# A change to a kernel

A Trainium2 kernel in raw Bass. Each change is traced through the code before it is run; then its result is given, and at the end why.

## The inputs

From the reference program:

~~~python
D_MODEL = 4096
BATCH = 1
SEQ = 256
DEPTH = 2
HEAD_DIM = 128
GRID_W = 64
Q_BLOCK = 128
NORM_EPS = 1e-6
NEG_INF = -1e30
A_HEADS = 16
A_KV_HEADS = 4
ROPE_THETA = 10000.0
B_HEADS = 16
NA_ROWS_MAX = 8
NA_COLS = 16
C_HEADS = 32
C_KV_HEADS = 8
C_WINDOW = 128
A_Q = A_HEADS * HEAD_DIM
A_KV = A_KV_HEADS * HEAD_DIM
B_W = B_HEADS * HEAD_DIM
AB_WIDTH = A_Q + B_W
AB_IN = A_Q + 2 * A_KV + 3 * B_W + AB_WIDTH
C_Q = C_HEADS * HEAD_DIM
C_KV = C_KV_HEADS * HEAD_DIM
C_IN = C_Q + 2 * C_KV + C_Q
N_EVEN = (DEPTH + 1) // 2
N_ODD = DEPTH // 2
kernel_name = "hybrid_gqa_natten_swa_gated_encoder"
_drawn_inputs = setup_inputs
def setup_inputs(seed: int = 0) -> dict:
    key = jax.random.key(seed)
    ks = jax.random.split(key, 12)
    f32 = jnp.float32
    x = jax.random.normal(ks[0], (BATCH, SEQ, D_MODEL), f32)
    norm_w = 1.0 + 0.02 * jax.random.normal(ks[1], (DEPTH, D_MODEL), f32)
    w_in_ab = jax.random.normal(ks[2], (N_EVEN, D_MODEL, AB_IN), f32) * D_MODEL ** -0.5
    w_out_ab = jax.random.normal(ks[3], (N_EVEN, AB_WIDTH, D_MODEL), f32) * AB_WIDTH ** -0.5
    q_norm_a = 1.0 + 0.02 * jax.random.normal(ks[4], (N_EVEN, HEAD_DIM), f32)
    k_norm_a = 1.0 + 0.02 * jax.random.normal(ks[5], (N_EVEN, HEAD_DIM), f32)
    rpb_b = 0.1 * jax.random.normal(ks[6], (N_EVEN, B_HEADS, 2 * NA_ROWS_MAX - 1, 2 * NA_COLS - 1), f32)
    w_in_c = jax.random.normal(ks[7], (N_ODD, D_MODEL, C_IN), f32) * D_MODEL ** -0.5
    w_out_c = jax.random.normal(ks[8], (N_ODD, C_Q, D_MODEL), f32) * C_Q ** -0.5
    sink_c = 0.5 * jax.random.normal(ks[9], (N_ODD, C_HEADS), f32)
    final_norm_w = 1.0 + 0.02 * jax.random.normal(ks[10], (D_MODEL,), f32)
    return {"x": x, "norm_w": norm_w, "w_in_ab": w_in_ab, "w_out_ab": w_out_ab,
            "q_norm_a": q_norm_a, "k_norm_a": k_norm_a, "rpb_b": rpb_b,
            "w_in_c": w_in_c, "w_out_c": w_out_c, "sink_c": sink_c,
            "final_norm_w": final_norm_w}
def setup_inputs(seed=0):
    import zlib
    import numpy as np
    out = dict(_drawn_inputs(seed))
    spreads = {}
    factors = {'norm_w': 8.0,
     'q_norm_a': 8.0,
     'k_norm_a': 8.0,
     'rpb_b': 7.11,
     'sink_c': 5.417,
     'final_norm_w': 2.852}
    for name, (base, spread) in spreads.items():
        noise = np.random.default_rng([zlib.crc32(name.encode()), seed]).standard_normal(out[name].shape)
        drawn = base * np.exp(spread * noise) if base else spread * noise
        out[name] = __import__('jax').numpy.asarray(drawn.astype(out[name].dtype))
    for name, factor in factors.items():
        out[name] = (out[name] * factor).astype(out[name].dtype)
    return out
~~~

## The kernel

This version passes the check below. Parts that the changes do not touch are left out, as marked.

~~~python
from contextlib import ExitStack
import numpy as np
import concourse.bass as bass
from concourse import mybir
ALU = mybir.AluOpType
ACT = mybir.ActivationFunctionType
AX_X = mybir.AxisListType.X
F32 = mybir.dt.float32
F32R = mybir.dt.float32r
P = 128
SEQ = 256
TT = SEQ // P
DM = 4096
KC = DM // P
HD = 128
GRP = 512
HB = GRP // HD
EPS = 1e-6
SCALE = float(HD) ** -0.5
# ... lines 20 to 29 left out
B_Q = A_V + A_KV_HEADS * HD
B_K = B_Q + B_HEADS * HD
# ... lines 32 to 37 left out
NB = KC
# ... lines 39 to 45 left out
XT_PIECES = ((0, 1), (1, 2), (2, 4), (4, 6), (6, 8), (8, 12), (12, 16), (16, 20), (20, 24), (24, 28), (28, KC))
XT_AT = {0: (5,), 2: (6,), 4: (7,), 6: (8,), 8: (9,), 10: (10,)}
# ... lines 48 to 59 stand in the diff
def head_at(p, b, offset):
    i, rest = divmod(b - offset - HEAD_STEP[p.side], HEAD_GAP)
    return i if rest == 0 and 0 <= i < HB else None
class Pair:
# ... lines 64 to 70 stand in the diff
        self.x0 = self.x00 + self.x_step * i
        if self.batch0 is not None:
            self.batch = self.batch0 + i
# ... lines 74 to 76 left out
def plan():
# ... lines 78 to 80 left out
    qk = lambda j: ((B_Q + g * j, g), (B_K + g * j, g))
# ... lines 82 to 115 left out
PLAN = plan()
ATTN_PAIRS = {p.batch0: p for _, pairs in PLAN for p in pairs if p.batch0 is not None}
H_FIRST_X = next(p.x00 for _, pairs in PLAN for p in pairs if p.side == "h")
X1_FIRST = next(p.n0 for _, pairs in PLAN for p in pairs if p.out == "x1")
X2_FIRST = next(p.n0 for _, pairs in PLAN for p in pairs if p.out == "x2")
PAIRS_ALL = sum(rounds * len(pairs) for rounds, pairs in PLAN)
def walk(eng, body):
    for rounds, pairs in PLAN:
# ... lines 124 to 126 left out
        else:
            with eng.Fori(0, rounds) as i:
                for p in pairs:
# ... lines 130 to 143 stand in the diff
    return p.n * NB + b + AHEAD, (b + AHEAD) % RING
def maxima_after(kind, h):
    return 2 * (h + 1) if kind in "AB" else 3 * (h + 1) - 32
# ... lines 147 to 158 stand in the diff
        base = (nc.sbuf_base - arena_bytes + 31) // 32 * 32
        top = [base]
        def place(name, shape, dt, at=None):
            size = int(np.prod(shape[1:])) * 4
            where = top[0] if at is None else at
            if at is None:
                top[0] += (size + 31) // 32 * 32
                assert top[0] <= base + arena_bytes - 32, (name, top[0] - base)
            return nc.alloc_sbuf_tensor_at(name, shape, dt, offset=where), where
        h_hi, h_at = place("h_hi", [P, KC, SEQ], F32R)
        h_lo, _ = place("h_lo", [P, KC, SEQ], F32R)
        y_hi, y_at = place("y_hi", [P, KC, SEQ], F32R)
        y_lo, _ = place("y_lo", [P, KC, SEQ], F32R)
        raw, _ = place("raw", [P, RING, 2, GRP], F32)
        w_hi, _ = place("w_hi", [P, RING, 2, GRP], F32R)
# ... lines 174 to 193 stand in the diff
        slope, _ = place("slope", [P, C_HEADS], F32)
        sq_cols, _ = place("sq_cols", [P, TT, 8], F32)
        sq_sum, _ = place("sq_sum", [P, TT], F32)
        sq_part, _ = place("sq_part", [P, TT], F32)
        var, _ = place("var", [P, TT * HB], F32)
        minus_half, _ = place("minus_half", [P, TT * HB], F32)
        rms, _ = place("rms", [P, TT], F32)
        head_rms, _ = place("head_rms", [P, TT * HB], F32)
        q_scale, _ = place("q_scale", [P, TT * HB], F32)
        neg_max, _ = place("neg_max", [P, TT], F32)
        exp_bias, _ = place("exp_bias", [P, TT], F32)
        sums, _ = place("sums", [P, TT], F32)
        sink_term, _ = place("sink_term", [P, TT], F32)
        total, _ = place("total", [P, TT], F32)
        inv_sum, _ = place("inv_sum", [P, TT], F32)
        warm, _ = place("warm", [P, 1], F32)
        xT, _ = place("xT", [P, KC, SEQ], F32, at=y_at)
        x_in, _ = place("x_in", [P, TT, DM], F32, at=y_at + KC * SEQ * 4)
        spin, _ = place("spin", [P, GRP], F32R, at=p_at)
# ... lines 213 to 238 stand in the diff
        fin_loaded = sem("fin_loaded")
# ... lines 240 to 244 left out
        drained = [sem("drained0"), sem("drained1")]
# ... lines 246 to 254 left out
        minus_half_set = sem("minus_half_set")
# ... lines 256 to 274 stand in the diff
        y_split = sem("y_split")
# ... lines 276 to 278 left out
        x2_steps = sem("x2_steps")
# ... lines 280 to 285 stand in the diff
            def load_x(k):
                cols = slice(k * GRP, (k + 1) * GRP)
                sp.dma_start(x_in[:, :, cols], x_rows[:, :, cols]).then_inc(x_loaded[k], 16)
            def load_xT(k):
                first, last_k = XT_PIECES[k]
                sp.dma_start(xT[:, first:last_k], x_cols[:, first:last_k]).then_inc(xT_loaded[k], 16)
# ... lines 292 to 294 left out
            def load_tables():
                for k, src in enumerate((cos_c, sin_c, cos_c, sin_c)):
                    sp.dma_start(table[:, k], src).then_inc(tables_loaded, 16)
                sp.dma_start(norm_bc[:, 0], q_norm.partition_broadcast(P)).then_inc(tables_loaded, 16)
                sp.dma_start(norm_bc[:, 1], k_norm.partition_broadcast(P)).then_inc(tables_loaded, 16)
                sp.dma_start(sink[:], sinks.partition_broadcast(P)).then_inc(tables_loaded, 16)
# ... lines 301 to 312 stand in the diff
                    if isinstance(p.n, int) and p.n * NB + b < RING:
                        pass
                    else:
                        sp.wait_ge(lo_ready, p.n * NB + b - RING + 1)
                    col, step = p.cols[g]
                    src = w[c * 2 * P:(c + 1) * 2 * P, bass.ds(col + step * p.i, GRP)]
# ... lines 319 to 321 left out
                    if p.n0 == 0:
                        if b in (1, 2, 3):
# ... lines 324 to 337 stand in the diff
                            sp.wait_ge(drained[k], 2 * p.n)
                            first = (p.x_batch0 + p.i) * 2 * GRP + k * GRP
                            sp.dma_start(x1_rows[:, :, bass.ds(first, GRP)], (za, zb)[k][:]) \
                                .then_inc(x1_stored[k], 16)
                        if b in (14, 18) and p.out == "x1":
# ... lines 343 to 360 stand in the diff
                        sp.dma_start(dist[:], neg_dist_c).then_inc(dist_loaded, 16)
                    if p.n0 == X2_FIRST and b >= 8 and b % 2 == 0:
                        if b == 8:
                            sp.wait_ge(block_done, X2_FIRST * NB)
                            sp.wait_ge(x1_stored[0], 16 * 4)
                            sp.wait_ge(x1_stored[1], 16 * 4)
                        m = (b - 8) // 2
                        if m < 4:
                            cols = slice(m * 2 * GRP, (m + 1) * 2 * GRP)
                            sp.dma_start(x_fin[:, :, cols], x1_rows[:, :, cols]).then_inc(fin_loaded, 16)
                        elif m < 8:
                            cols = slice((m - 4) * 2 * GRP, (m - 3) * 2 * GRP)
# ... lines 373 to 390 left out
        def _(act):
# ... lines 392 to 419 left out
            def drain(p, g, out, n):
                act.wait_ge(block_done, n * NB + (DONE0 if g == 0 else NB))
                for t in range(TT):
                    src, scale = proj[g][t], rms[:, t:t + 1]
# ... lines 424 to 434 left out
            act.wait_ge(raw_loaded[1], 16)
# ... lines 436 to 441 stand in the diff
                    if b == 0 and p.before not in (None, "x1", "x2"):
                        drain(p, 1, p.before, p.n - 1)
                    if b == DRAIN0 and p.out not in ("x1", "x2"):
                        if p.n0 == 0:
                            act.wait_ge(pow_done, 1)
                        if p.n0 == X1_FIRST + 4:
                            act.wait_ge(pow_done, 7)
                            act.wait_ge(x1_stored[0], 16 * 4)
# ... lines 450 to 466 stand in the diff
            def attend(p, b):
                i = head_at(p, b, TO_PROBS)
                if i is not None:
                    h = p.batch * HB + i
                    act.wait_ge(maxima, maxima_after(p.side, h))
                    for t in range(TT):
                        scale = {"A": q_scale[:, t * HB + i:t * HB + i + 1], "B": 1.0, "C": SCALE}[p.side]
                        last = nc.scalar.activation(probs[:, t], sc_ps[:, t], ACT.Exp, bias=exp_bias[:, t:t + 1],
                                                    scale=scale, accum_out=sums[:, t:t + 1])
                    if p.side == "C":
                        last = nc.scalar.activation(sink_term[:], exp_bias[:], ACT.Exp, bias=sink[:, bass.ds(h - 32, 1)])
                    last.then_inc(probs_ready, 1)
                if head_at(p, b, TO_PROBS) == 0 and p.side in ("A", "C"):
                    act.wait_ge(drained[1], 2 * p.n)
                    if p.batch0 > 0:
                        act.wait_ge(pv_done, p.batch * HB)
# ... lines 483 to 507 stand in the diff
            for first, last_col in OUT_PIECES:
                cols = slice(first, last_col)
                nc.scalar.activation(x_fin[:, 1, cols], x_fin[:, 1, cols], ACT.Copy, scale=rms[:, 1:2]) \
                    .then_inc(scaled_act, 1)
        @block.vector
        def _(dve):
# ... lines 514 to 577 left out
            def rope(b, cos, sin, k, for_k):
# ... lines 579 to 597 left out
                if b == 2:
# ... lines 599 to 611 left out
                    else:
                        nc.vector.tensor_scalar(q_scale[:], head_rms[:], SCALE, None, ALU.mult).then_inc(roped, 1)
            def attend(p, b):
                i = head_at(p, b, TO_PROBS)
                if i is not None:
                    h = p.batch * HB + i
# ... lines 618 to 628 stand in the diff
                        nc.vector.scalar_tensor_tensor(sc_ps[:], dist[:], slope[:, bass.ds(h - 32, 1)], sc_ps[:],
                                                       ALU.mult, ALU.add).then_inc(maxima, 1)
                        dve.wait_ge(maxima, m + 1)
                    dst = exp_bias if p.side == "B" else neg_max
                    nc.vector.tensor_reduce(dst[:], sc_ps[:], AX_X, ALU.max, negate=True).then_inc(maxima, 1)
                    if p.side == "A":
                        dve.wait_ge(maxima, m + 1)
                        scales = q_scale[:].rearrange("p (t h) -> p t h", t=TT)[:, :, i]
                        nc.vector.tensor_tensor(exp_bias[:], neg_max[:], scales, ALU.mult).then_inc(maxima, 1)
                    if p.side == "C":
                        dve.wait_ge(maxima, m + 2)
                        nc.vector.tensor_scalar(exp_bias[:], neg_max[:], SCALE, neg_sink[:, bass.ds(h - 32, 1)],
                                                ALU.mult, ALU.min).then_inc(maxima, 1)
# ... lines 642 to 652 stand in the diff
                    for t in range(TT):
# ... lines 654 to 675 stand in the diff
                for t in range(TT):
                    z = (za, zb)[g]
                    nc.vector.tensor_tensor(z[:, t], proj[g][t][:], z[:, t], ALU.add).then_inc(drained[g], 1)
# ... lines 679 to 689 left out
            def add_x2(p, g, n, groups):
# ... lines 691 to 704 left out
                nc.vector.tensor_tensor(sq_sum[:], sq_sum[:], sq_part[:], ALU.add).then_inc(x2_steps, 1)
                for t in range(TT):
# ... lines 707 to 712 stand in the diff
                            first_x(b + FIRST_AHEAD)
                        first_squares(b)
                    if b == 0 and p.before == "kv":
# ... lines 716 to 726 stand in the diff
                        add_x2(p, 1, p.n - 1, (p.n - 1 - X2_FIRST) * 2 + 1)
# ... lines 728 to 737 left out
                    if p.side == "A":
                        if b == 0:
                            dve.wait_ge(drained[0], 2 * p.n)
                        rope(b, cos_q, sin_q, p.batch + 1, False)
# ... lines 742 to 764 stand in the diff
                        attend(p, b)
            walk(dve, body)
            n, steps, cols = PAIRS_ALL - 1, 4 * 7, slice(7 * GRP, 8 * GRP)
            dve.wait_ge(x2_steps, steps)
# ... lines 769 to 789 left out
        def _(pe):
            def three_passes(dst, hi, lo, r_hi, r_lo, start, stop):
                nc.tensor.matmul(dst, hi, r_hi, start=start, stop=False)
                nc.tensor.matmul(dst, hi, r_lo, start=False, stop=False)
                return nc.tensor.matmul(dst, lo, r_hi, start=False, stop=stop)
# ... lines 795 to 811 left out
            def product(p, b):
                g, c = BLOCKS[b]
                hi, lo = (y_hi, y_lo) if p.w in ("out_ab", "out_c") else (h_hi, h_lo)
                slot = b % RING
                pe.wait_ge(lo_ready, p.n * NB + b + 1)
                if c == 0 and p.n0 > 0:
                    pe.wait_ge(drained[g], 2 * p.n)
# ... lines 819 to 825 stand in the diff
                by_tile = p.last and b == NB - 1
                for j, t in [(j, t) for t in range(TT) for j in range(2)] if by_tile else \
                        [(j, t) for j in range(2) for t in range(TT)]:
                    k = 2 * c + j
                    toks = slice(t * P, (t + 1) * P)
                    last = three_passes(proj[g][t][:], hi[:, k, toks], lo[:, k, toks], w_hi[:, slot, j],
                                        w_lo[:, slot, j], k == 0, k == KC - 1)
                    if by_tile and j == 1:
# ... lines 834 to 887 stand in the diff
                        cols, hi, lo = slice(0, HD), pick_hi, pick_lo
# ... lines 889 to 911 stand in the diff
                        first_block()
# ... lines 913 to 915 left out
def constants():
# ... lines 917 to 921 left out
    for h, coord in enumerate((pos // GRID_W, pos % GRID_W)):
        ang = coord.astype(np.float32)[:, None] * inv.astype(np.float32)[None, :]
        lo = h * half
# ... lines 925 to 927 left out
    tiles = lambda a: np.ascontiguousarray(a.reshape(TT, P, -1).transpose(1, 0, 2).astype(np.float32))
    dist = np.abs(pos[:, None] - pos[None, :])
# ... lines 930 to 936 stand in the diff
        "slopes_c": np.broadcast_to(slopes.astype(np.float32), (P, C_HEADS)).copy(),
# ... lines 938 to 977 left out
~~~

## The check

Each version is built for the chip and then run in the instruction-level simulator with its race detector on. The run must end, and the outputs must be finite and agree with the reference within bounds. A version can fail by a data race, a semaphore race, a deadlock, NaN or inf, wrong values, a read of memory that it has not written, or a refusal by the build. The simulator fills memory that was never written with NaN and refuses most reads of bytes that still belong to an earlier tile.

## Change 1, to the kernel above

~~~diff
--- before.py
+++ after.py
@@ -48,12 +48,16 @@
 X_AT = range(10, 26, 2)
 SQUARES_AT = range(13, 29, 2)
 SPINS = 9
-Q_ROUNDS = {"A": (5, 6), "C": (3, 4)}
-BQ_ROUNDS, BK_ROUNDS = (1, 2), (3, 4)
-HEAD_STEP = {"A": 7, "B": 5, "C": 5}
+QB = 32
+NQ = P // QB
+HEAD_X = 3 * TT
+TURN_X = TT * HB
+TURN_AT = {"k_norm": (3,), "A": (3,), "k": (0,), "C": (0,), "qk": (0, 3), "h": (0, 3)}
+SP_LEAD = 7
+FETCH_AFTER, SPLIT_AFTER = 2, 4
+HEAD_STEP = {"A": 8, "B": 5, "C": 5}
 HEAD_GAP = 5
-TO_PROBS, TO_PT, TO_GT, TO_PV, TO_Y, TO_REST = 1, 3, 4, 5, 6, 7
-H_STEPS = (2, 4, 6, 8)
+TO_PROBS, TO_TURN, TO_FETCH, TO_PT, TO_PV, TO_Y, TO_REST = 1, 2, 4, 5, 7, 7, 8
 FIRST_AHEAD = 2
 OUT_PIECES = ((0, GRP), (GRP, 2 * GRP), (2 * GRP, 4 * GRP), (4 * GRP, 6 * GRP), (6 * GRP, DM))
 DRAIN0 = DONE0
@@ -64,7 +68,7 @@
     def __init__(self, w, cols, out, side, before, batch=None, x_batch=None, v=None):
         self.w, self.cols, self.out, self.side, self.before = w, cols, out, side, before
         self.batch0, self.x_batch0, self.v0 = batch, x_batch, v
-        self.x_uses = {"none": 0, "k_norm": 2, "k": 2, "A": 2, "B": 0, "C": 2, "qk": 4, "h": 4}[side]
+        self.x_uses = {"none": 0, "k_norm": 1, "k": 1, "A": 1, "B": 0, "C": 1, "qk": 2, "h": 2}[side]
     def at(self, i):
         self.i = i
         self.n = self.n0 + self.n_step * i
@@ -130,14 +134,8 @@
                     body(p.at(i))
 def kv_head(p):
     return {"A": p.batch, "B": None, "C": p.batch - (8 if p.batch0 < 12 else 12)}[p.side]
-def rounds_at(p, b):
-    if p.side in ("A", "C", "k", "k_norm"):
-        to = "q" if p.side in "AC" else "k"
-        steps = Q_ROUNDS["A" if p.side in ("A", "k_norm") else "C"]
-        return [(n, to, n) for n, step in enumerate(steps) if step == b]
-    if p.side == "qk":
-        return [(n, "qk"[n // 2], n % 2) for n, step in enumerate(BQ_ROUNDS + BK_ROUNDS) if step == b]
-    return []
+def turns_at(p, b):
+    return [k for k, step in enumerate(TURN_AT.get(p.side, ())) if step == b]
 def ahead(p, b):
     if p.last and b + AHEAD >= NB:
         return None
@@ -147,12 +145,14 @@
 def inverses_after(kind, h):
     return h + 1 if kind in "AB" else 2 * (h + 1) - 32
 def build(nc, x, x_cols, w_in_ab, w_out_ab, w_in_c, w_out_c, norm_cols, q_norm, k_norm, final_w, bias_b, sinks,
-          ident_c, cos_c, sin_c, neg_dist_c, slopes_c, out):
+          cos_c, sin_c, neg_dist_c, slopes_c, out):
     weights = {"in_ab": w_in_ab, "out_ab": w_out_ab, "in_c": w_in_c, "out_c": w_out_c}
     x_rows = x.rearrange("(t p) n -> p t n", p=P)
     out_rows = out.rearrange("(t p) n -> p t n", p=P)
     x1_dram = nc.dram_tensor("x1_residual", [SEQ, DM], F32, kind="Internal").ap()
     x1_rows = x1_dram.rearrange("(t p) n -> p t n", p=P)
+    head_turn = nc.dram_tensor("head_turn", [NQ, QB, NQ, HEAD_X * QB], F32, kind="Internal").ap()
+    group_turn = nc.dram_tensor("group_turn", [NQ, QB, NQ, TURN_X * QB], F32, kind="Internal").ap()
     with ExitStack() as ctx:
         arena_bytes = (nc.sbuf_usable_end - nc.sbuf_base) // 32 * 32 - 32
         arena = ctx.enter_context(nc.sbuf_tensor("arena", [P, arena_bytes], mybir.dt.uint8))
@@ -174,20 +174,19 @@
         w_lo, _ = place("w_lo", [P, RING, 2, GRP], F32R)
         za, _ = place("za", [P, TT, GRP], F32)
         zb, _ = place("zb", [P, TT, GRP], F32)
-        qT_hi, q_at = place("qT_hi", [P, HB, SEQ], F32R)
-        qT_lo, _ = place("qT_lo", [P, HB, SEQ], F32R)
-        kT_hi, _ = place("kT_hi", [P, HB, SEQ], F32R)
-        kT_lo, _ = place("kT_lo", [P, HB, SEQ], F32R)
+        qT_hi, q_at = place("qT_hi", [P, TURN_X, P], F32R)
+        qT_lo, _ = place("qT_lo", [P, TURN_X, P], F32R)
+        kT_hi, k_at = place("kT_hi", [P, TURN_X, P], F32R)
+        kT_lo, k_lo_at = place("kT_lo", [P, TURN_X, P], F32R)
         v_hi, _ = place("v_hi", [P, TT, GRP], F32R)
         v_lo, _ = place("v_lo", [P, TT, GRP], F32R)
         pick_hi, _ = place("pick_hi", [P, TT, HD], F32R)
         pick_lo, _ = place("pick_lo", [P, TT, HD], F32R)
         probs, p_at = place("probs", [P, TT, SEQ], F32)
-        probsT_hi, _ = place("probsT_hi", [P, TT, SEQ], F32R)
-        probsT_lo, _ = place("probsT_lo", [P, TT, SEQ], F32R)
-        y, _ = place("y", [P, SEQ], F32)
         table, t_at = place("table", [P, 4, TT, HD], F32)
-        ident, _ = place("ident", [P, P], F32)
+        top[0] -= TT * HD * 4
+        headT_hi, headT_at = place("headT_hi", [P, NQ, HEAD_X, QB], F32R)
+        headT_lo, land_at = place("headT_lo", [P, NQ, HEAD_X, QB], F32R)
         norm_w, _ = place("norm_w", [P, 2, KC], F32)
         sink, _ = place("sink", [P, C_HEADS], F32)
         neg_sink, _ = place("neg_sink", [P, C_HEADS], F32)
@@ -213,26 +212,37 @@
         x_fin, _ = place("x_fin", [P, TT, DM], F32, at=h_at)
         fin_w, _ = place("fin_w", [P, DM], F32, at=h_at + TT * DM * 4)
         swap, _ = place("swap", [P, TT, GRP], F32, at=q_at)
+        head_stage, _ = place("head_stage", [P, NQ, HEAD_X, QB], F32, at=headT_at)
+        head_land, _ = place("head_land", [P, NQ, HEAD_X, QB], F32, at=land_at)
+        landing, _ = place("landing", [P, NQ, TURN_X, QB], F32, at=headT_at)
+        q_stage, _ = place("q_stage", [P, NQ, TURN_X, QB], F32, at=q_at)
+        k_stage, _ = place("k_stage", [P, NQ, TURN_X, QB], F32, at=k_at)
+        h_stage, _ = place("h_stage", [P, NQ, TURN_X, QB], F32, at=k_lo_at)
         norm_bc, _ = place("norm_bc", [P, 2, HD], F32, at=p_at)
-        bias, _ = place("bias", [P, 2, TT, SEQ], F32, at=t_at)
+        bias, _ = place("bias", [P, TT, SEQ], F32, at=t_at)
         dist, _ = place("dist", [P, TT, SEQ], F32, at=t_at)
         cos_q, sin_q, cos_k, sin_k = (table[:, k] for k in range(4))
         proj = [[ctx.enter_context(nc.psum_tensor(f"proj{g}{t}", [P, GRP], F32)) for t in range(TT)]
                 for g in range(2)]
         sc_ps = ctx.enter_context(nc.psum_tensor("sc_ps", [P, TT, SEQ], F32))
-        tr_ps = ctx.enter_context(nc.psum_tensor("tr_ps", [P, TT, SEQ], F32))
-        o_ps = ctx.enter_context(nc.psum_tensor("o_ps", [P, TT, SEQ], F32))
-        x_ps = ctx.enter_context(nc.psum_tensor("x_ps", [P, 2, SEQ], F32))
+        o_ps = ctx.enter_context(nc.psum_tensor("o_ps", [P, SEQ], F32))
+        flat = lambda tile: tile[:].rearrange("p a x r -> p (a x r)")
+        by_tokens = lambda ap: ap.rearrange("p q t r -> p t q r")
+        gateT = by_tokens(head_land[:, :, 2 * TT:])
+        q_of = lambda tile, i, t: tile[:, t * HB + i]
+        def k_of(tile, kv):
+            heads = tile[:].rearrange("p (t h) n -> p t h n", t=TT)
+            return heads[:, :, kv] if isinstance(kv, int) else \
+                heads[:, :, bass.ds(kv, 1)].rearrange("p t a n -> p t (a n)")
         def sem(name):
             return ctx.enter_context(nc.semaphore(name))
         x_loaded = [sem(f"x_loaded{k}") for k in range(DM // GRP)]
         xT_loaded = [sem(f"xT_loaded{k}") for k in range(len(XT_PIECES))]
         half_loaded = [sem("half_loaded0"), sem("half_loaded1")]
-        ident_loaded = sem("ident_loaded")
         norm_loaded = sem("norm_loaded")
         tables_loaded = sem("tables_loaded")
         raw_loaded = [sem(f"raw_loaded{k}") for k in range(RING)]
-        bias_loaded = [sem("bias_loaded0"), sem("bias_loaded1")]
+        bias_loaded = sem("bias_loaded")
         dist_loaded = sem("dist_loaded")
         res_loaded = [sem("res_loaded0"), sem("res_loaded1")]
         x1_stored = [sem("x1_stored0"), sem("x1_stored1")]
@@ -256,19 +266,21 @@
         var_ready = sem("var_ready")
         pow_done = sem("pow_done")
         roped = sem("roped")
-        x_filled = sem("x_filled")
+        turned = sem("turned")
+        turn_out = sem("turn_out")
+        turn_in = sem("turn_in")
         x_hi = sem("x_hi")
-        x_drained = sem("x_drained")
+        x_split = sem("x_split")
         scored = sem("scored")
         maxima = sem("maxima")
         probs_ready = sem("probs_ready")
         inverses = sem("inverses")
         gate_scaled = sem("gate_scaled")
-        pt_filled = sem("pt_filled")
+        head_turned = sem("head_turned")
+        head_out = sem("head_out")
+        head_in = sem("head_in")
         pt_hi_ready = sem("pt_hi_ready")
         pt_split = sem("pt_split")
-        gt_filled = sem("gt_filled")
-        gt_ready = sem("gt_ready")
         pv_done = sem("pv_done")
         y_made = sem("y_made")
         y_hi_ready = sem("y_hi_ready")
@@ -280,6 +292,12 @@
         scaled = sem("scaled")
         scaled_act = sem("scaled_act")
         TABLE_STEPS, ROPE_STEPS = 8, 9
+        def turn_tiles(p, k):
+            if p.side == "h":
+                return (za, zb)[k], (k_stage, h_stage)[k], None, None
+            if p.side in ("k_norm", "k") or k == 1:
+                return (za, zb)[k], k_stage, kT_hi, kT_lo
+            return za, q_stage, qT_hi, qT_lo
         block = ctx.enter_context(nc.Block())
         @block.sync
         def _(sp):
@@ -301,12 +319,22 @@
                 sp.dma_start(slope[:], slopes_c).then_inc(tables_loaded, 16)
             def load_bias(p, i):
                 head = (p.batch - 4) * HB + i
-                if p.batch0 == 4 and i < 2:
-                    sp.wait_ge(roped, 5 * ROPE_STEPS)
-                if not (p.batch0 == 4 and i < 2 and isinstance(p.i, int)):
-                    sp.wait_ge(maxima, maxima_after("B", p.batch * HB + i - 2))
+                sp.wait_ge(maxima, maxima_after("B", p.batch * HB + i - 1))
                 src = bias_b[bass.ds(head, 1)].rearrange("a (t p) k -> p (a t) k", p=P)
-                sp.dma_start(bias[:, i % 2], src).then_inc(bias_loaded[i % 2], 16)
+                sp.dma_start(bias[:], src).then_inc(bias_loaded, 16)
+            def put_turn(p, k):
+                sp.wait_ge(turned, p.x0 + k + 1)
+                _, stage, _, _ = turn_tiles(p, k)
+                for q in range(NQ):
+                    rows = slice(q * QB, (q + 1) * QB)
+                    sp.dma_start(group_turn[:, :, q].rearrange("j a n -> a j n"),
+                                 stage[rows].rearrange("p j x r -> p j (x r)")).then_inc(turn_out, 16)
+            def put_head(p, i):
+                sp.wait_ge(head_turned, p.batch * HB + i + 1)
+                for q in range(NQ):
+                    rows = slice(q * QB, (q + 1) * QB)
+                    sp.dma_start(head_turn[:, :, q].rearrange("j a n -> a j n"),
+                                 head_stage[rows].rearrange("p j x r -> p j (x r)")).then_inc(head_out, 16)
             def body(p):
                 w = weights[p.w]
                 for b, (g, c) in enumerate(BLOCKS):
@@ -324,14 +352,20 @@
                             load_xT(b + 1)
                         for k in XT_AT.get(b - 4, ()):
                             load_xT(k)
-                        if b == 5:
-                            sp.dma_start(ident[:], ident_c).then_inc(ident_loaded, 16)
                         if b in X_AT:
                             load_x((b - X_AT[0]) // 2)
                         if b == 17:
                             load_tables()
-                    if p.side == "B" and b in (2, 7, 12, 17):
-                        load_bias(p, (b - 2) // 5)
+                    if p.side == "B" and b in (8, 13, 18, 23):
+                        load_bias(p, (b - 8) // 5)
+                    for k in turns_at(p, b - SP_LEAD):
+                        put_turn(p, k)
+                    if p.side in ("A", "B", "C"):
+                        i = head_at(p, b, TO_TURN + SP_LEAD)
+                        if i is None and b == NB - 1 and p.side == "A":
+                            i = HB - 1
+                        if i is not None:
+                            put_head(p, i)
                     if p.side == "h" and p.batch0 is None:
                         if b in (8, 10):
                             k = (b - 8) // 2
@@ -343,18 +377,18 @@
                             k = (b - 14) // 4
                             if k == 0:
                                 sp.wait_ge(x1_stored[0], 16 * (p.n - X1_FIRST))
-                                sp.wait_ge(x_drained, p.x0 + 2)
+                                sp.wait_ge(x_split, p.x0 + 1)
                             else:
-                                sp.wait_ge(x_drained, p.x0 + 4)
+                                sp.wait_ge(x_split, p.x0 + 2)
                                 sp.wait_ge(x1_stored[1], 16 * (p.n - X1_FIRST))
                             sp.dma_start((za, zb)[k][:], x_rows[:, :, bass.ds(p.cols[k][0] + p.cols[k][1] * p.i, GRP)]) \
                                 .then_inc(res_loaded[k], 16)
-                    if p.n0 == X1_FIRST and b in (10, 28):
-                        k = (b - 10) // 18
+                    if p.n0 == X1_FIRST and b in (10, 30):
+                        k = (b - 10) // 20
                         if k == 0:
-                            sp.wait_ge(x_filled, p.x0)
+                            sp.wait_ge(turned, p.x0)
                         else:
-                            sp.wait_ge(gt_filled, 8 * HB)
+                            sp.wait_ge(head_turned, 8 * HB)
                         sp.dma_start((za, zb)[k][:], x_rows[:, :, k * GRP:(k + 1) * GRP]).then_inc(res_loaded[k], 16)
                     if p.side == "k" and p.batch0 is None and p.n0 == ATTN_PAIRS[8].n0 - 1 and b == 10:
                         sp.wait_ge(maxima, maxima_after("B", 2 * A_HEADS - 1))
@@ -436,6 +470,8 @@
             nc.scalar.activation(w_hi[:, 1], raw[:, 1], ACT.Copy).then_inc(hi_ready, 1)
             def body(p):
                 for b in range(NB):
+                    if p.side in ("A", "B", "C"):
+                        finish_y(p, b)
                     split_hi_at(p, b)
                     if p.n0 == 0 and b + FIRST_AHEAD < KC // 2:
                         first_x(b + FIRST_AHEAD)
@@ -450,17 +486,24 @@
                             act.wait_ge(x1_stored[1], 16 * 4)
                             act.wait_ge(summed, 4 * 4 + 1)
                         drain(p, 0, p.out, p.n)
-                    for k, dst, m in rounds_at(p, b):
-                        act.wait_ge(x_filled, p.x0 + k + 1)
-                        dst = {"q": qT_hi, "k": kT_hi}[dst]
-                        nc.scalar.activation(dst[:, 2 * m:2 * m + 2], x_ps[:], ACT.Copy).then_inc(x_hi, 1)
-                    if p.side == "h" and b in H_STEPS:
-                        m = H_STEPS.index(b)
-                        act.wait_ge(x_filled, p.x0 + m + 1)
-                        for j in range(2):
-                            k = (p.x_batch0 + p.i) * 8 + 2 * m + j
-                            last = nc.scalar.activation(h_hi[:, bass.ds(k, 1)].rearrange("p a n -> p (a n)"), x_ps[:, j],
-                                                        ACT.Copy, scale=norm_w[:, 1, bass.ds(k, 1)])
+                    for k in turns_at(p, b - FETCH_AFTER):
+                        act.wait_ge(turn_out, 16 * NQ * (p.x0 + k + 1))
+                        if k > 0:
+                            act.wait_ge(x_split, p.x0 + k)
+                        nc.scalar.dma_start(flat(landing), group_turn.rearrange("j a q n -> (j a) (q n)")) \
+                            .then_inc(turn_in, 16)
+                    for k in turns_at(p, b - SPLIT_AFTER):
+                        _, _, hi, _ = turn_tiles(p, k)
+                        act.wait_ge(turn_in, 16 * (p.x0 + k + 1))
+                        if p.side == "h":
+                            for m in range(HB):
+                                c = (p.x_batch0 + p.i) * 8 + k * HB + m
+                                last = nc.scalar.activation(
+                                    h_hi[:, bass.ds(c, 1)].rearrange("p a (t q r) -> p (a t) q r", t=TT, q=NQ),
+                                    by_tokens(landing[:, :, m::HB]), ACT.Copy, scale=norm_w[:, 1, bass.ds(c, 1)])
+                        else:
+                            last = nc.scalar.activation(hi[:].rearrange("p x (q r) -> p x q r", q=NQ),
+                                                        landing[:].rearrange("p q x r -> p x q r"), ACT.Copy)
                         last.then_inc(x_hi, 1)
                     if p.side in ("A", "B", "C"):
                         attend(p, b)
@@ -483,25 +526,28 @@
                     cols = bass.ds(kv_head(p) * HD, HD)
                     nc.scalar.activation(pick_hi[:], v_hi[:, :, cols].bitcast(F32), ACT.Copy).then_inc(v_picked, 1)
                     nc.scalar.activation(pick_lo[:], v_lo[:, :, cols].bitcast(F32), ACT.Copy).then_inc(v_picked, 1)
+                i = head_at(p, b, TO_FETCH)
+                if i is not None:
+                    h = p.batch * HB + i
+                    act.wait_ge(head_out, 16 * NQ * (h + 1))
+                    if p.batch0 > 0 or i > 0:
+                        act.wait_ge(y_split, h)
+                    nc.scalar.dma_start(flat(head_land), head_turn.rearrange("j a q n -> (j a) (q n)")) \
+                        .then_inc(head_in, 16)
                 i = head_at(p, b, TO_PT)
                 if i is not None:
                     h = p.batch * HB + i
-                    act.wait_ge(pt_filled, h + 1)
-                    nc.scalar.activation(probsT_hi[:], tr_ps[:], ACT.Copy).then_inc(pt_hi_ready, 1)
-                i = head_at(p, b, TO_GT)
-                if i is not None:
-                    h = p.batch * HB + i
-                    act.wait_ge(gt_filled, h + 1)
-                    if p.batch0 > 0 or i > 0:
-                        act.wait_ge(y_split, h)
-                    nc.scalar.activation(y[:], o_ps[:, 1], ACT.Copy).then_inc(gt_ready, 1)
-                i = head_at(p, b, TO_Y)
+                    act.wait_ge(head_in, 16 * (h + 1))
+                    nc.scalar.activation(headT_hi[:, :, :2 * TT], head_land[:, :, :2 * TT], ACT.Copy) \
+                        .then_inc(pt_hi_ready, 1)
+            def finish_y(p, b):
+                i = head_at(p, b, TO_REST)
                 if i is not None:
                     h = p.batch * HB + i
                     row = (p.batch - (8 if p.side == "C" else 0)) * HB + i
                     act.wait_ge(y_made, h + 1)
-                    nc.scalar.activation(y_hi[:, bass.ds(row, 1)].rearrange("p a n -> p (a n)"), y[:], ACT.Copy) \
-                        .then_inc(y_hi_ready, 1)
+                    nc.scalar.activation(y_hi[:, bass.ds(row, 1)].rearrange("p a (t q r) -> p (a t) q r", t=TT, q=NQ),
+                                         gateT, ACT.Copy).then_inc(y_hi_ready, 1)
             walk(act, body)
             act.wait_ge(pow_done, 8)
             act.wait_ge(x2_steps, 4 * 7 + 3)
@@ -618,11 +664,8 @@
                     m = maxima_after(p.side, h - 1)
                     dve.wait_ge(scored, h + 1)
                     if p.side == "B":
-                        if i < 2:
-                            dve.wait_ge(bias_loaded[i], 32 * (p.batch - 4) + 16)
-                        else:
-                            dve.wait_ge(bias_loaded[i - 2], 32 * (p.batch - 4) + 32)
-                        nc.vector.scalar_tensor_tensor(sc_ps[:], sc_ps[:], SCALE, bias[:, i % 2], ALU.mult, ALU.add) \
+                        dve.wait_ge(bias_loaded, 16 * ((p.batch - 4) * HB + i + 1))
+                        nc.vector.scalar_tensor_tensor(sc_ps[:], sc_ps[:], SCALE, bias[:], ALU.mult, ALU.add) \
                             .then_inc(maxima, 1)
                         dve.wait_ge(maxima, m + 1)
                     if p.side == "C":
@@ -642,11 +685,27 @@
                 i = head_at(p, b, TO_PT)
                 if i is not None:
                     h = p.batch * HB + i
+                    dve.wait_ge(pt_hi_ready, h + 1)
+                    nc.vector.tensor_tensor(headT_lo[:, :, :2 * TT], head_land[:, :, :2 * TT], headT_hi[:, :, :2 * TT].bitcast(F32),
+                                            ALU.subtract) \
+                        .then_inc(pt_split, 1)
+                i = head_at(p, b, TO_Y)
+                if i is not None:
+                    h = p.batch * HB + i
+                    dve.wait_ge(pv_done, h + 1)
+                    nc.vector.tensor_tensor(gateT,
+                                            o_ps[:].rearrange("p (t q r) -> p t q r", t=TT, q=NQ), gateT, ALU.mult) \
+                        .then_inc(y_made, 1)
+                i = head_at(p, b, TO_TURN)
+                if i is not None:
+                    h = p.batch * HB + i
                     dve.wait_ge(probs_ready, h + 1)
                     if p.side == "C":
                         nc.vector.tensor_tensor(total[:], sums[:], sink_term[:], ALU.add).then_inc(inverses, 1)
                         dve.wait_ge(inverses, inverses_after("C", h) - 1)
                     nc.vector.reciprocal(inv_sum[:], (total if p.side == "C" else sums)[:]).then_inc(inverses, 1)
+                    columns = head_stage[:].rearrange("p j x r -> p x j r")
+                    nc.vector.transpose(columns[:, :2 * TT], probs[:].rearrange("p t (k j r) -> p (t k) j r", k=TT, j=NQ))
                     dve.wait_ge(inverses, inverses_after(p.side, h))
                     if i == 0:
                         dve.wait_ge(drained[1], 2 * p.n)
@@ -654,22 +713,43 @@
                         z = zb[:, t, i * HD:(i + 1) * HD]
                         last = nc.vector.tensor_scalar(z, z, inv_sum[:, t:t + 1], None, ALU.mult)
                     last.then_inc(gate_scaled, 1)
-                    dve.wait_ge(pt_hi_ready, h + 1)
-                    nc.vector.tensor_tensor(probsT_lo[:], tr_ps[:], probsT_hi[:].bitcast(F32), ALU.subtract) \
-                        .then_inc(pt_split, 1)
+                    dve.wait_ge(gate_scaled, h + 1)
+                    nc.vector.transpose(columns[:, 2 * TT:], zb[:, :, i * HD:(i + 1) * HD].rearrange("p t (j r) -> p t j r", j=NQ)) \
+                        .then_inc(head_turned, 1)
+            def finish_y(p, b):
                 i = head_at(p, b, TO_REST)
                 if i is not None:
                     h = p.batch * HB + i
                     row = (p.batch - (8 if p.side == "C" else 0)) * HB + i
                     dve.wait_ge(y_hi_ready, h + 1)
-                    nc.vector.tensor_tensor(y_lo[:, bass.ds(row, 1)].rearrange("p a n -> p (a n)"), y[:],
-                                            y_hi[:, bass.ds(row, 1)].rearrange("p a n -> p (a n)").bitcast(F32),
-                                            ALU.subtract).then_inc(y_split, 1)
-                i = head_at(p, b, TO_Y)
-                if i is not None:
-                    h = p.batch * HB + i
-                    dve.wait_ge(pv_done, h + 1)
-                    nc.vector.tensor_tensor(y[:], o_ps[:, 0], y[:], ALU.mult).then_inc(y_made, 1)
+                    by_row = lambda tile: tile[:, bass.ds(row, 1)].rearrange("p a (t q r) -> p (a t) q r", t=TT, q=NQ)
+                    nc.vector.tensor_tensor(by_row(y_lo), gateT, by_row(y_hi).bitcast(F32), ALU.subtract) \
+                        .then_inc(y_split, 1)
+            def turn(p, k):
+                source, stage, _, _ = turn_tiles(p, k)
+                if p.side in ("A", "k_norm"):
+                    dve.wait_ge(roped, ROPE_STEPS * (1 if p.side == "k_norm" else p.batch + 2))
+                else:
+                    dve.wait_ge(drained[k], 2 * p.n)
+                nc.vector.transpose(stage[:].rearrange("p j x r -> p x j r"),
+                                    source[:].rearrange("p t (h j r) -> p (t h) j r", h=HB, j=NQ)).then_inc(turned, 1)
+            def split_turn(p, k):
+                _, _, hi, lo = turn_tiles(p, k)
+                dve.wait_ge(x_hi, p.x0 + k + 1)
+                if p.side == "h":
+                    for m in range(HB):
+                        c = (p.x_batch0 + p.i) * 8 + k * HB + m
+                        for t in range(TT):
+                            chunk = lambda tile: tile[:, bass.ds(c, 1), t * P:(t + 1) * P] \
+                                .rearrange("p a (q r) -> p (a q) r", q=NQ)
+                            last = nc.vector.scalar_tensor_tensor(chunk(h_lo), landing[:, :, t * HB + m],
+                                                                  norm_w[:, 1, bass.ds(c, 1)], chunk(h_hi).bitcast(F32),
+                                                                  ALU.mult, ALU.subtract)
+                else:
+                    rows = lambda tile: tile[:].rearrange("p x (q r) -> p x q r", q=NQ)
+                    last = nc.vector.tensor_tensor(rows(lo), landing[:].rearrange("p q x r -> p x q r"),
+                                                   rows(hi).bitcast(F32), ALU.subtract)
+                last.then_inc(x_split, 1)
             def add_x1(g, n):
                 dve.wait_ge(block_done, n * NB + (DONE0 if g == 0 else NB))
                 dve.wait_ge(res_loaded[g], 16 * (n - X1_FIRST + 1))
@@ -707,6 +787,8 @@
                     nc.vector.tensor_tensor(x_fin[:, t, cols], za[:, t], fin_w[:, cols], ALU.mult).then_inc(x2_steps, 1)
             def body(p):
                 for b in range(NB):
+                    if p.side in ("A", "B", "C"):
+                        finish_y(p, b)
                     split_lo(p, b)
                     if p.n0 == 0:
                         if b + FIRST_AHEAD < KC // 2:
@@ -716,11 +798,6 @@
                         drain_v(p, 1, p.n - 1)
                     if b == DRAIN0 and p.out == "vg":
                         drain_v(p, 0, p.n)
-                    for k, dst, m in rounds_at(p, b):
-                        dve.wait_ge(x_hi, p.x0 + k + 1)
-                        hi, lo = {"q": (qT_hi, qT_lo), "k": (kT_hi, kT_lo)}[dst]
-                        nc.vector.tensor_tensor(lo[:, 2 * m:2 * m + 2], x_ps[:], hi[:, 2 * m:2 * m + 2].bitcast(F32),
-                                                ALU.subtract).then_inc(x_drained, 1)
                     if b == 0 and p.before == "x1":
                         add_x1(1, p.n - 1)
                     if b == 0 and p.before == "x2":
@@ -742,23 +819,16 @@
                     if p.side == "h":
                         if b in (1, 3):
                             square_x1(p, (b - 1) // 2)
-                        if b in H_STEPS:
-                            m = H_STEPS.index(b)
-                            dve.wait_ge(x_hi, p.x0 + m + 1)
-                            for j in range(2):
-                                k = (p.x_batch0 + p.i) * 8 + 2 * m + j
-                                last = nc.vector.scalar_tensor_tensor(
-                                    h_lo[:, bass.ds(k, 1)].rearrange("p a n -> p (a n)"), x_ps[:, j],
-                                    norm_w[:, 1, bass.ds(k, 1)],
-                                    h_hi[:, bass.ds(k, 1)].rearrange("p a n -> p (a n)").bitcast(F32),
-                                    ALU.mult, ALU.subtract)
-                            last.then_inc(x_drained, 1)
                         if p.out == "kv" and b == 10:
                             dve.wait_ge(summed, 4 * 4 + 1)
                             nc.vector.tensor_scalar(var[:, 0:TT], sq_sum[:], 1.0 / DM, EPS, ALU.mult, ALU.add) \
                                 .then_inc(var_ready, 1)
                         if p.out == "kv" and b == 12:
                             nc.vector.memset(sq_sum[:], 0.0).then_inc(summed, 1)
+                    for k in turns_at(p, b):
+                        turn(p, k)
+                    for k in turns_at(p, b - SPLIT_AFTER):
+                        split_turn(p, k)
                     if p.side in ("A", "B", "C"):
                         if p.side == "C" and p.batch0 == 8 and b == 0:
                             dve.wait_ge(dist_loaded, 16)
@@ -819,7 +889,7 @@
                 if p.n0 == 0 and g == 0:
                     pe.wait_ge(first_split, c + 1)
                 if p.n0 == X1_FIRST + 4 and g == 0:
-                    pe.wait_ge(x_drained, H_FIRST_X + c + 1)
+                    pe.wait_ge(x_split, H_FIRST_X + c // 2 + 1)
                 if p.n0 in (X1_FIRST, X2_FIRST) and g == 0:
                     first = 0 if p.n0 == X1_FIRST else 32
                     pe.wait_ge(y_split, first + 2 * c + 2)
@@ -834,54 +904,26 @@
                         last.then_inc(last_tile, 1)
                 if not by_tile:
                     last.then_inc(block_done, 1)
-            def heads_round(p, k, src, i):
-                if isinstance(p.x0, int) and p.x0 + k == 0:
-                    pe.wait_ge(ident_loaded, 16)
-                if not (isinstance(p.x0, int) and p.x0 + k == 0):
-                    pe.wait_ge(x_drained, p.x0 + k)
-                for j in range(2):
-                    for t in range(TT):
-                        d = (2 * i + j) * HD
-                        last = nc.tensor.transpose(x_ps[:, j, t * P:(t + 1) * P], src[:, t, d:d + HD], ident[:])
-                last.then_inc(x_filled, 1)
             def attend(p, b):
                 kv = kv_head(p)
                 i = head_at(p, b, 0)
                 if i is not None:
                     h = p.batch * HB + i
                     if i == 0:
-                        pe.wait_ge(x_drained, p.x0 + p.x_uses)
+                        pe.wait_ge(x_split, p.x0 + p.x_uses)
                     if p.batch0 > 0 or i > 0:
                         pe.wait_ge(probs_ready, h)
-                    k_hi, k_lo = (k[:, i] if p.side == "B" else k[:, bass.ds(kv, 1)].rearrange("p a n -> p (a n)")
-                                  for k in (kT_hi, kT_lo))
+                    k_hi, k_lo = (k_of(tile, i if p.side == "B" else kv) for tile in (kT_hi, kT_lo))
                     for t in range(TT):
-                        toks = slice(t * P, (t + 1) * P)
-                        last = three_passes(sc_ps[:, t], qT_hi[:, i, toks], qT_lo[:, i, toks], k_hi, k_lo, True, True)
+                        last = three_passes(sc_ps[:, t].rearrange("p (t n) -> p t n", t=TT), q_of(qT_hi, i, t),
+                                            q_of(qT_lo, i, t), k_hi, k_lo, True, True)
                     last.then_inc(scored, 1)
-                i = head_at(p, b, TO_PT)
-                if i is not None:
-                    h = p.batch * HB + i
-                    pe.wait_ge(probs_ready, h + 1)
-                    for kt in range(TT):
-                        for t in range(TT):
-                            last = nc.tensor.transpose(tr_ps[:, kt, t * P:(t + 1) * P],
-                                                       probs[:, t, kt * P:(kt + 1) * P], ident[:])
-                    last.then_inc(pt_filled, 1)
-                i = head_at(p, b, TO_GT)
-                if i is not None:
-                    h = p.batch * HB + i
-                    pe.wait_ge(gate_scaled, h + 1)
-                    if p.batch0 > 0 or i > 0:
-                        pe.wait_ge(y_made, h)
-                    for t in range(TT):
-                        last = nc.tensor.transpose(o_ps[:, 1, t * P:(t + 1) * P], zb[:, t, i * HD:(i + 1) * HD], ident[:])
-                    last.then_inc(gt_filled, 1)
                 i = head_at(p, b, TO_PV)
                 if i is not None:
                     h = p.batch * HB + i
                     pe.wait_ge(pt_split, h + 1)
-                    pe.wait_ge(gt_ready, h + 1)
+                    if p.batch0 > 0 or i > 0:
+                        pe.wait_ge(y_made, h)
                     if p.side == "B":
                         cols, hi, lo = slice(i * HD, (i + 1) * HD), v_hi, v_lo
                     else:
@@ -889,23 +931,12 @@
                         if i == 0:
                             pe.wait_ge(v_picked, 2 * (p.batch + 1 - (0 if p.side == "A" else 4)))
                     for kt in range(TT):
-                        last = three_passes(o_ps[:, 0], hi[:, kt, cols], lo[:, kt, cols], probsT_hi[:, kt],
-                                            probsT_lo[:, kt], kt == 0, kt == TT - 1)
+                        keys = [by_tokens(tile[:, :, kt:2 * TT:TT]) for tile in (headT_hi, headT_lo)]
+                        last = three_passes(o_ps[:].rearrange("p (t q r) -> p t q r", t=TT, q=NQ), hi[:, kt, cols],
+                                            lo[:, kt, cols], keys[0], keys[1], kt == 0, kt == TT - 1)
                     last.then_inc(pv_done, 1)
             def body(p):
                 for b in range(NB):
-                    for k, dst, m in rounds_at(p, b):
-                        if p.side in ("A", "k_norm"):
-                            if k == 0:
-                                pe.wait_ge(roped, ROPE_STEPS * (1 if p.side == "k_norm" else p.batch + 2))
-                        elif m == 0:
-                            pe.wait_ge(drained[k // 2], 2 * p.n)
-                        heads_round(p, k, zb if p.side == "qk" and dst == "k" else za, m)
-                    if p.side == "h" and b in H_STEPS:
-                        m = H_STEPS.index(b)
-                        if m in (0, 2):
-                            pe.wait_ge(drained[m // 2], 2 * p.n)
-                        heads_round(p, m, (za, zb)[m // 2], m % 2)
                     if p.side in ("A", "B", "C"):
                         attend(p, b)
                     if p.n0 == 0 and b == 0:
@@ -930,7 +961,6 @@
     neg_dist = np.where(dist <= C_WINDOW, -dist.astype(np.float64), NEG)
     slopes = np.exp2(-8.0 * np.arange(1, C_HEADS + 1) / C_HEADS) / SCALE
     return {
-        "ident_c": np.eye(P, dtype=np.float32),
         "cos_c": tiles(cos),
         "sin_c": tiles(sin),
         "neg_dist_c": tiles(neg_dist),
~~~

### Trace

1. Hunks in order.
 - Constants: the PE rounds give way to QB=32, NQ=4, HEAD_X=6, TURN_X=8, TURN_AT, SP_LEAD=7, FETCH_AFTER=2, SPLIT_AFTER=4 and new TO_* offsets; HEAD_STEP A becomes 8.
 - `Pair.x_uses` is halved; `rounds_at` becomes `turns_at`; `ident_c` goes.
 - New DRAM scratch `head_turn` and `group_turn`, one copy each.
 - SBUF: qT/kT reshaped; probsT, y and ident dropped; `headT_hi`/`headT_lo` added, starting 1024 B inside `table`; stage, land and landing views aliased; bias becomes one buffer.
 - PSUM: tr_ps and x_ps go, o_ps shrinks.
 - Semaphores: turned, turn_out, turn_in, x_split, head_turned, head_out, head_in replace the fill and drain ones.
 - SP: `put_turn`, `put_head`, bias loads at 8, 13, 18, 23; residual waits renamed.
 - ACT: fetch DMAs, hi splits, `finish_y`. DVE: `turn`, `split_turn`, head transposes, gate product, `finish_y`. PE: the transposes go; score and PV operands are re-indexed.

2. Layout. A 32x32 block transpose gives stage[q*32+a, j, x, r] = in[q*32+r, x, j*32+a]. `put_turn` writes group_turn[j, a, q, (x r)], and the fetch reads partition (j a), free (q n). So landing[j*32+a, q, x, r] = in[q*32+r, x, j*32+a]: the full transpose. The split writes "p x (q r)", with x = t*4+h. `q_of` takes t*HB+i and `k_of` takes (t h) at kv: consistent. For PV, x = t*TT+kt, and `kt:2*TT:TT` picks both t: right values.

3. Aliasing sizes. headT_hi is 4*6*32*4 = 3072 B; landing is 4096 B, so it covers headT_hi and 1024 B of head_land. The table overlap takes `sin_k`, index 3 only. `k_norm` is the user of sin_k; its turn waits `roped` at ROPE_STEPS before the put and the fetch into landing. Bias and dist use 2048 B at t_at, clear of headT_hi at t_at+3072.

4. Is bias loaded over cos_q/sin_q too early, now that the roped wait is gone? The first B head waits maxima_after("B", 15) = 32. Head 15's scores follow `x_split`, which follows `turn`, which waits on roped. Closed by that chain.

5. Head pipeline with gap 5, head i starting at S. Turn S+2, fetch S+4, hi/lo split S+5, PV and gate product S+7, `finish_y` S+8. Does head i+1's transpose into head_stage (= headT_hi), also at S+7, hit PV reading headT_hi? On DVE the TO_Y branch stands before TO_TURN and has `dve.wait_ge(pv_done, h + 1)`. Ordered. The fetch of i+1 at S+9 waits `y_split, h`, so gateT has been consumed. DRAM head_turn is rewritten only after head_turned i+2, which lies behind pv_done of i, which lies behind head_in of i. That ring holds.

6. Deadlock through SP? `put_head` of A's last head would fall at b = 8+15+9 = 32; the `b == NB - 1` clause covers it at 31. The X1 residual wait moved from 28 to 30, after the last put at 5+15+9 = 29. No cycle appears here.

7. RING and AHEAD stand in lines left out, but the printed lines bound them. The product uses `slot = b % RING` for every pair, so the RING must divide 32. The ACT prologue's last copy before `body` is slot 1, so AHEAD looks like 2. If RING were 2, `put_turn` at b = s+7 would need lo_ready from DVE step s+3, while ACT at step s+2 would already be waiting on turn_out: stuck. RING 4 fits the scheme: the put at s+7 needs only block s+3, split at step s+1.

8. Now group_turn on a pair with two turns, "qk" or "h", steps (0, 3). Turn 0: DVE step 0, put at SP b=7, fetch at ACT step 2, `split_turn` at step 4. Turn 1: DVE step 3, put at SP b=10. Does anything make put 1 wait until fetch 0 has finished reading group_turn?
 - `put_turn` waits only `turned, p.x0 + k + 1`, i.e. x0+2. On DVE, turn 1 (step 3) comes before split_turn 0 (step 4), so that count says nothing of fetch 0.
 - turn 1 itself waits on drained[1], unrelated to the fetch.
 - `act.wait_ge(x_split, p.x0 + k)` protects landing before fetch 1, on the reader side; it does not hold the SP write.

9. The remaining gate is SP's `lo_ready` at b=10: p.n*32 + 10 - 4 + 1, so block 6, which DVE splits at step 4 by `split_lo`. That stands ahead of `split_turn(0)` in the same step. Its hi half comes from ACT's `split_hi_at` at step 4, ahead of ACT's `turn_in` wait. So the chain proves that fetch 0 was issued at ACT step 2, not that it completed.

10. Could queue order close it? Fetch 0 is issued from ACT, put 1 from SP. The Trainium skill's DMA page says nothing orders DMAs across the 16 engines and that the completion semaphore is the ordering available. turn_in for fetch 0 is not awaited on any path into put 1. So group_turn may be rewritten while fetch 0 still reads it: an unordered write after read in DRAM.

11. Does turn_out also mix? Put 1 is issued only after ACT has passed its x0+1 wait (step 2 precedes step 4 on ACT), so the count of 64*(x0+1) comes from turn 0 alone. No semaphore race there.

12. Remaining: k_stage and h_stage lie over kT, whose last score readers have finished by then. Single-turn pairs have the prior pair's split_turn ahead of the next turn on DVE, so group_turn is safe there. Engine operands stay within partition plus three dimensions.

13. Weighing: layout, head pipeline and aliases hold. The DRAM reuse between the two turns of a qk or h pair has no ordering, so a race report on group_turn is expected at the first qk pair. Doubt remains because RING and AHEAD are inferred; with their sum one lower, the lo_ready gate would come after split_turn 0 and close the gap.

Verdict before the run: it fails with a data race (chance of passing: 33 in 100).

### Result

The version failed with a data race.

~~~text
RaceCondition: Single-core race (core 0)
WRITE(group_turn) without proper synchronization with prior op READ(group_turn) that updates turn_in to 96, but this WRITE only waited on turn_in >= 80. Both are SDMA packets (numbered per (queue, engine) ring, over the whole run, in the order their producers registered them): prior is packets on HWDGE queue of Activation (qActDynamicHW) engines 0,1,2,3,4,5,6,7,8,9,10,11,12,13,14,15 (#23 on engine 0); current is packets on HWDGE queue of SP (qSPDynamicHW) engines 0,1,2,3,4,5,6,7,8,9,10,11,12,13,14,15 (#318 on engine 0): different DMA queues, and nothing but a waited semaphore orders packets ac [cut]
Prior Instruction I-4032 : ACT DMACopy wait:S[turn_out]>=384 out=[dt.float32@landing_97_set:[[1024, 128], [1, 1024]]] in=[dt.float32@group_turn_set:[[1024, 128], [1, 1024]]] queue=qActDynamicHW mode=Copy oob_is_err=True cce_op=AluOpType.bypass single_packet=False ant_dge_precooked=True  update:S[turn_in]+=16
Current Instruction I-682 :  SP DMACopy wait:S[turned]>=7 out=[dt.float32@group_turn_set:[[1024, 32], [32768, 4], [1, 256]]] in=[dt.float32@k_stage_99_set:[[1024, 32], [256, 4], [1, 256]]] queue=qSPDynamicHW mode=Copy oob_is_err=True cce_op=AluOpType.bypass single_packet=False ant_dge_precooked=True  update:S[turn_out]+=16
~~~

## Trying a fix

Steps 8 to 10 of the trace found this. In the message, `turned>=7` gives `p.x0` = 5, `k` = 1; the read is fetch 0 of that pair, the sixth fetch, which brings `turn_in` to 96, while the write only knows of 80. `put_turn` must wait for that fetch; the "h" pairs share the line.

~~~diff
--- before.py
+++ after.py
@@ -325,4 +325,6 @@
             def put_turn(p, k):
                 sp.wait_ge(turned, p.x0 + k + 1)
+                if k > 0:
+                    sp.wait_ge(turn_in, 16 * (p.x0 + k))
                 _, stage, _, _ = turn_tiles(p, k)
                 for q in range(NQ):
~~~

Put 1 now starts only after fetch 0 has landed. That fetch needs only put 0, issued at `b` = 7, and ACT step 2, so no cycle arises at `b` = 10. Fetch 1 increments `turn_in` only after put 1, hence after the new wait, so no semaphore race follows. Between pairs, `x_hi` and `split_turn` already order the reuse. The risk lies in the later "h", C and x1 parts, where a fault may have stayed hidden. Chance of passing: 76 in 100.

The patched version passed the check.

The run confirms that the added `turn_in` wait orders put 1 after fetch 0 without a deadlock, and no second fault showed. The try's argument against a cycle at `b` = 10 also rested on the values of RING and AHEAD, whose lines are left out; the pass is what bears it out. The patch cures the fault for the "qk" and "h" pairs at once. It gives up only the overlap of put 1 with fetch 0, and SP's later DMAs queue behind that wait. `put_head` needs no such line: `pt_hi_ready` already carries the fetch's completion to DVE before the next head's turn.

## Why change 1 failed

The rule is on the Trainium skill's DMA page: nothing orders DMAs across the 16 engines, and a DMA's completion semaphore is the ordering an author has. It holds for a write after a read as well, unless the two packets lie in one ring, that is one queue of one DMA engine. Here the queues differ, so no packet of the put shares a ring with one of the fetch.

Before the change no DRAM scratch lay on this path. PE transposed into `x_ps`, and `heads_round` waited `x_drained` at `p.x0 + k` before every round after the first, so the earlier contents had been read. The change carried that wait over to the landing tile, as `act.wait_ge(x_split, p.x0 + k)`, but not to the scratch that SP rewrites. A chip is exposed too, since a late read could fetch turn 1's bytes.

The trace in hindsight. Steps 8 to 10 decided it: turn 1 precedes split 0, and neither `turned` nor `lo_ready` carries fetch 0's completion. Step 11 has a loose reason, "comes from turn 0 alone": of the count 384 only 64 come from this turn, and 320 from the five turns before it; its finding of no mix stands. Steps 7, 9 and 13 rested on a RING and AHEAD that are not printed (4 and 2, inferred). The result settles that doubt in substance: the put knew only `turn_in` 80, so no ring gate covered the fetch. Step 12 asserted that kT's score readers had finished without quoting the wait. The patched version keeps those aliases and passed the check.

To carry over. When data is passed through a DRAM scratch by a put and a fetch whose packets do not share a ring, and the scratch is used again, check that the second put is ordered after the first fetch's completion, by a wait on its semaphore or by a chain of waits that starts from it; a wait guarding the landing tile does not guard the scratch.
